# A change to a kernel

A Trainium2 kernel in Tile. Each change is traced through the code before it is run; then its result is given, and at the end why.

## The inputs

From the reference program:

~~~python
D_MODEL = 1024
BATCH = 1
SEQ = 256
DEPTH = 2
BLOCK = 128
EPS = 1e-6
ML_HEADS = 4
ML_HEAD_DIM = 128
ML_WIDTH = ML_HEADS * ML_HEAD_DIM
ML_CONV = 4
SG_GROUPS = 4
SG_GROUP_DIM = 128
SG_WIDTH = SG_GROUPS * SG_GROUP_DIM
FOX_HEADS = 4
FOX_HEAD_DIM = 128
FOX_WIDTH = FOX_HEADS * FOX_HEAD_DIM
DIFF_HEADS = 4
DIFF_QK_DIM = 64
DIFF_V_DIM = 128
DIFF_WIDTH = DIFF_HEADS * DIFF_V_DIM
ROPE_THETA = 500000.0
ROPE_DIMS = DIFF_QK_DIM // 4
D_FF = 2816
N_EXPERTS = 8
TOP_K = 2
D_FF_EXPERT = 3584
EVEN_SPLITS = (ML_WIDTH, ML_WIDTH, ML_WIDTH, ML_WIDTH, 2 * ML_HEADS, SG_WIDTH, SG_WIDTH)
ODD_SPLITS = (FOX_WIDTH, FOX_WIDTH, FOX_WIDTH, FOX_HEADS,
              DIFF_HEADS * 2 * DIFF_QK_DIM, DIFF_HEADS * 2 * DIFF_QK_DIM, DIFF_WIDTH)
EVEN_PROJ = sum(EVEN_SPLITS)
ODD_PROJ = sum(ODD_SPLITS)
kernel_name = "hybrid_mlstm_gmlp_fox_diff_moe"
~~~

The reference program's inputs, by name, type and shape:

~~~text
x: float32 [1, 256, 1024]
even_norm_mix: float32 [1, 1024]
even_w_in: float32 [1, 1024, 3080]
even_ml_conv_w: float32 [1, 4, 1024]
even_ml_conv_b: float32 [1, 1024]
even_ml_gate_b: float32 [1, 2, 4]
even_ml_norm_g: float32 [1, 512]
even_sg_norm_g: float32 [1, 512]
even_sg_w: float32 [1, 4, 128, 128]
even_sg_b: float32 [1, 4, 128]
even_w_out: float32 [1, 1024, 1024]
even_norm_ffn: float32 [1, 1024]
ffn_w_gate_up: float32 [1, 1024, 5632]
ffn_w_down: float32 [1, 2816, 1024]
odd_norm_mix: float32 [1, 1024]
odd_w_in: float32 [1, 1024, 3076]
odd_fox_f_b: float32 [1, 4]
odd_diff_lambda: float32 [1, 4, 64]
odd_diff_norm_g: float32 [1, 128]
odd_w_out: float32 [1, 1024, 1024]
odd_norm_ffn: float32 [1, 1024]
moe_w_router: float32 [1, 1024, 8]
moe_w_gate_up: float32 [1, 8, 1024, 7168]
moe_w_down: float32 [1, 8, 3584, 1024]
final_norm: float32 [1024]
~~~

## The kernel

This version passes the check below. Parts that the changes do not touch are left out, as marked.

~~~python
import math
from contextlib import ExitStack, contextmanager
import numpy as np
import concourse.bass as bass
import concourse.tile as tile
from concourse import mybir
from concourse._compat import with_exitstack
F32 = mybir.dt.float32
F32R = mybir.dt.float32r
BF16 = mybir.dt.bfloat16
I32 = mybir.dt.int32
AF = mybir.ActivationFunctionType
OP = mybir.AluOpType
AX = mybir.AxisListType
PSUM = bass.MemoryType.PSUM
D = 1024
S = 256
H = 4
EPS = 1e-6
DFF = 2816
NE = 8
# ... lines 22 to 32 stand in the diff
C_CONVW = 32
C_CONVB = 64
C_SGB = 72
C_MLG = 76
C_DNG = 80
C_GI = 81
C_GF = 82
C_FF = 83
C_COS = 84
C_SIN = 100
N_CONST = 116
@with_exitstack
def body(ctx: ExitStack, tc: tile.TileContext, x_in, cst_in, lam_in, sgg_in, sgw_in, eg_in, fg_in, wr_in, fin_in,
         ew_s, ew_t, ew_o, ff_gu, ff_d, ow_s, ow_t, ow_o, moe_gu, moe_d, out):
    nc = tc.nc
    PE, ACT, DVE, POOL, SP = nc.tensor, nc.scalar, nc.vector, nc.gpsimd, nc.sync
    const = ctx.enter_context(tc.tile_pool(name="const", bufs=1))
    main = ctx.enter_context(tc.tile_pool(name="main", bufs=1))
    hl_p = ctx.enter_context(tc.tile_pool(name="hl", bufs=HL_BUFS))
    raw_p = ctx.enter_context(tc.tile_pool(name="raw", bufs=1))
    pre_stack = ctx.enter_context(ExitStack())
    pre = pre_stack.enter_context(tc.tile_pool(name="pre", bufs=1, side="right"))
    ring = [(raw_p, f"raw{i}") for i in range(RAW_BUFS)]
    spare = [ring.pop() for _ in range(SPARE)]
    def more_slots(n):
        p = ctx.enter_context(tc.tile_pool(name=f"raw_{len(ring)}", bufs=1, reuse_waits="tile"))
        ring.extend((p, f"raw{len(ring)}") for _ in range(n))
    def take(shape, dt, keep=False):
        p, name = slot = ring.pop(0)
        if not keep:
            ring.append(slot)
        r = p.tile(shape, dt, name=name)
        return (r, slot) if keep else r
    def load(*srcs):
        r, slot = take([128, 1024], F32, keep=True)
        n = 1024 // len(srcs)
        for i, src in enumerate(srcs):
            SP.dma_start(r[:, i * n:(i + 1) * n], src)
        return r, slot
    def split(half, cuts=1):
        r, slot = half
        hi = hl_p.tile([128, 1024], F32R, name="whi")
        p, name = spare[0]
        lo = p.tile([128, 1024], F32R, name=name)
        ring.append(spare.pop(0))
        spare.append(slot)
        n = 1024 // cuts
        for i in range(0, 1024, n):
# ... lines 81 to 98 stand in the diff
                hi, lo, done = split(raw, cuts)
            n = 2048 // k
            for i in range(k // 2):
                tiles.append((hi[:, i * n:(i + 1) * n], lo[:, i * n:(i + 1) * n]))
        if log is not None:
            log.append(done)
        return tiles
    def mm3(o, a, b, first, last):
# ... lines 107 to 112 stand in the diff
        return pair[0][:, k, sl], pair[1][:, k, sl]
    TS = (slice(0, 128), slice(128, 256))
    NS = (slice(0, 512), slice(512, 1024))
    cst = const.tile([128, N_CONST], F32, name="cst")
    ACT.dma_start(cst, cst_in)
    x_sb, x_slots = zip(*(take([128, D], F32, keep=True) for _ in range(2)))
    w0 = []
    for n in range(2):
        for t in range(2):
            SP.dma_start(x_sb[t][:, NS[n]], x_in[:, t, NS[n]])
        w0.append(load(ew_s[0][n]))
# ... lines 124 to 126 left out
    POOL.memset(ident, 0.0)
    POOL.affine_select(ident, ident, pattern=[[-1, 128]], base=0, channel_multiplier=1,
                       compare_op=OP.not_equal, fill=1.0)
    ones = const.tile([128, 128], F32, name="ones")
    DVE.memset(ones, 1.0)
    mhalf = const.tile([128, 8], F32, name="mhalf")
    ACT.activation(mhalf, ones[:, :8], AF.Copy, scale=-0.5)
# ... lines 134 to 136 left out
    POOL.affine_select(sel, ones[:4, None, :128].to_broadcast([4, 4, 128]), pattern=[[-1, 4], [0, 128]], base=0,
                       channel_multiplier=1, compare_op=OP.is_equal, fill=0.0)
    def junk(n, pool=pre):
        return pool.tile([128, 512], BF16, name="junk")[:, :n]
    def rms_scale(pool, ss, n, name, w, gain=1.0):
        ms = pool.tile([128, w], F32, name=name + "_ms")
        DVE.tensor_scalar(ms, ss, 1.0 / n, EPS, op0=OP.mult, op1=OP.add)
        r = pool.tile([128, w], F32, name=name + "_r")
        POOL.tensor_tensor(r, ms, mhalf[:, :w], op=OP.pow)
        if gain != 1.0:
            r2 = pool.tile([128, w], F32, name=name + "_r2")
            DVE.tensor_scalar(r2, r, gain, None, op0=OP.mult)
            return r2
        return r
    def scale_split(p, g, dst, k0, t):
        f = pre.tile([128, 4, 128], F32, name="ssplit", bufs=2)
        scaled = DVE.tensor_mul(f, p, g[:, :, None].to_broadcast([128, 4, 128]))
        hi, lo = (d[:, k0:k0 + 4, TS[t]] for d in dst)
        return scaled, ACT.activation(hi, f, AF.Copy), DVE.tensor_sub(lo, f, hi.bitcast(F32))
    @contextmanager
    def behind(*instructions):
        with ExitStack() as st:
            for i in instructions:
                st.enter_context(tc.issue_after(i.ins))
            yield
    class Norm:
        def __init__(self, psum, idx):
            self.psum, self.idx, self.n = psum, idx, 0
            self.hT = (main.tile([128, 8, 256], F32R, name="hTh"), main.tile([128, 8, 256], F32R, name="hTl"))
            self.ss = pre.tile([128, 2, 2], F32, name="nss", bufs=2)
        def half(self, t, n, added=None, mm=None):
# ... lines 168 to 170 left out
        def turn(self, t, n):
            xs = x_sb[t][:, NS[n]]
            p = self.psum.tile([128, 4, 128], F32, name="wk")
            for k in range(4):
                transpose(p[:, k], xs[:, k * 128:(k + 1) * 128])
            c0 = C_NORM + 8 * self.idx + 4 * n
            self.last = scale_split(p, cst[:, c0:c0 + 4], self.hT, 4 * n, t)
            if (t, n) != (1, 0):
                self.square(t, n)
# ... lines 180 to 198 left out
    def split_T(psum, y, dst, k0, t, scale=None):
        p = psum.tile([128, 4, 128], F32, name="wk")
# ... lines 201 to 208 left out
    def proj_tok(hT, src0, src1, psum, t_outer=False):
        acc = [psum.tile([128, 512], F32, name="acc") for _ in range(2)]
        w = []
        for kg, src in enumerate((src0, src1)):
# ... lines 213 to 222 left out
    def proj_chan(hT, src, psum, tag="acc", mid=None, **kw):
        acc = [psum.tile([128, 256], F32, name=tag) for _ in range(2)]
# ... lines 225 to 232 left out
    def gate_weights(pool, raw, width, groups):
        hi, lo = (pool.tile([128, 8, width], F32R, name=n) for n in ("gwh", "gwl"))
# ... lines 235 to 240 left out
    def gate_proj(gw, hT, psum, mid=None):
        g = psum.tile([gw[0].shape[2], 256], F32, name="wk")
# ... lines 243 to 250 left out
        ACT.activation(az, az, AF.Exp, scale=-1.0)
        ACT.activation(az, az, AF.Ln, bias=1.0)
        lf = pool.tile([n, 256], F32, name="lsf")
        DVE.tensor_scalar(lf, z, bias, 0.0, op0=OP.add, op1=OP.min)
        DVE.tensor_sub(lf, lf, az)
        return lf
    def x_add(acc, t, n):
        xs = x_sb[t][:, NS[n]]
        return DVE.tensor_add(xs, acc, xs)
    def out_proj(yT, src, psum, done):
        acc = [[psum.tile([128, 512], F32, name="acc") for _ in range(2)] for _ in range(2)]
# ... lines 262 to 268 left out
        for t in range(2):
            for n in range(2):
                for k in range(4, 8):
                    mm = mm3(acc[t][n], cols(yT, k, TS[t]), (w[k][0][:, NS[n]], w[k][1][:, NS[n]]), False, k == 7)
                with behind(*wait):
                    added = x_add(acc[t][n], t, n)
                wait = done(t, n, added, mm) or ()
    def even_mixer(psum, pool, nm):
        hT = nm.hT
        qk = []
        for i in range(4):
            if i == 0:
                acc = proj_chan(hT, None, psum, after=nm.lasts, loaded=w0, cuts=2)
                nm.bcast()
            else:
                with behind(*nm.last):
                    acc = proj_chan(hT, ew_s[i], psum)
# ... lines 286 to 327 left out
        ACT.activation(fl_r, fl_r, AF.Exp, scale=-1.0)
        va = [pool.tile([128, 4, 129], F32, name=f"va{t}") for t in range(2)]
        acc = proj_tok(hT, ew_t[0], ew_t[1], psum)
        for t in range(2):
            DVE.memset(va[t][:, :, 128:129], 1.0)
            ACT.activation(va[t][:, :, 0:128], acc[t].rearrange("p (h d) -> p h d", h=4), AF.Copy,
                           scale=nm.r[:, t:t + 1])
        cp = psum.tile([128, 2, 3, 4], F32, name="wk")
# ... lines 336 to 345 left out
            mp = psum.tile([128, 4, 128], F32, name="wk")
# ... lines 347 to 354 left out
        kp = psum.tile([128, 4, 128], F32, name="wk")
# ... lines 356 to 361 left out
            c_ps = psum.tile([128, 2, 129], F32, name="wk")
# ... lines 363 to 368 left out
            sp = psum.tile([128, 4, 128], F32, name="wk")
# ... lines 370 to 375 left out
                n_ps = psum.tile([128, 2, 129], F32, name="wk")
# ... lines 377 to 382 left out
                    i_ps = psum.tile([128, 2, 129], F32, name="wk")
# ... lines 384 to 404 left out
        POOL.affine_select(sgm, sgm, pattern=[[0, 4], [1, 128]], base=0, channel_multiplier=-1,
                           compare_op=OP.is_ge, fill=0.0)
        sgg = pool.tile([128, 512], F32, name="sgg")
        SP.dma_start(sgg, sgg_in.to_broadcast([128, 512]))
        acc = proj_tok(hT, ew_t[2], ew_t[3], psum)
# ... lines 410 to 418 left out
            mp = psum.tile([128, 4, 128], F32, name="wk")
# ... lines 420 to 425 left out
        yT = (main.tile([128, 8, 256], F32R, name="yTh"), main.tile([128, 8, 256], F32R, name="yTl"))
        acc = proj_tok(hT, ew_t[4], ew_t[5], psum)
# ... lines 428 to 436 left out
        acc = proj_tok(hT, ew_t[6], ew_t[7], psum, t_outer=True)
# ... lines 438 to 444 left out
    def ffn(psum, pool, nm, done):
        hT = nm.hT
        acc = None
        NP = DFF // 256
        acts = {}
        def up(p):
            a = (pool.tile([128, 2, 256], F32R, name="ah", bufs=3), pool.tile([128, 2, 256], F32R, name="al", bufs=3))
            gu = []
# ... lines 453 to 456 left out
            for i in range(2):
                g, u = gu.pop(0) if gu else proj_chan(hT, ff_gu[2 * p + i], psum, "wk")
                gs = pool.tile([128, 256], F32, name="gs", bufs=2)
# ... lines 460 to 462 left out
                at = pool.tile([128, 256], F32, name="at", bufs=2)
# ... lines 464 to 468 left out
        def down(p):
            w = split_block(ff_d[p], 2)
            a = acts.pop(p)
            for k in range(2):
                for t in range(2):
                    for n in range(2):
                        mm3(acc[t][n], cols(a, k, TS[t]), (w[k][0][:, NS[n]], w[k][1][:, NS[n]]),
                            p == 0 and k == 0, False)
# ... lines 477 to 487 left out
        for p in range(NP):
            up(p)
            if p == 1:
                acc = [[psum.tile([128, 512], F32, name="acc") for _ in range(2)] for _ in range(2)]
# ... lines 492 to 494 left out
    def odd_mixer(psum, nm, release):
        hT = nm.hT
        stack = [ExitStack() for _ in range(3)]
        late, mid, pool = (st.enter_context(tc.tile_pool(name=n, bufs=1, side="right"))
# ... lines 499 to 504 left out
        after = [(nm.last[1], nm.added)]
# ... lines 506 to 508 left out
        for i in range(4):
            with behind(*(nm.last if i else ())):
                acc = proj_chan(hT, ow_s[i], psum, after=None if i else after)
# ... lines 512 to 548 left out
        def softmax_rows(lp, nk, n):
            lg = mid.tile([128, n, 256], F32, name="lg", bufs=3)
            mx = mid.tile([128, n], F32, name="mx", bufs=2)
            nm_ = mid.tile([128, n], F32, name="nm", bufs=2)
            sm = mid.tile([128, n], F32, name="sm", bufs=3)
# ... lines 554 to 563 left out
            p = psum.tile([128, 2, 128], F32, name="wk")
# ... lines 565 to 570 left out
        for t in range(2):
            nk = 128 * (t + 1)
            for hh in range(2):
                lp = psum.tile([128, 2, 256], F32, name="wk")
# ... lines 575 to 585 left out
        for i in range(2):
            acc = proj_tok(hT, ow_t[2 * i], ow_t[2 * i + 1], psum)
            d = mid.tile([128, 4, 256], F32, name=f"dT{i}")
            for t in range(2):
# ... lines 590 to 593 left out
                pr = mid.tile([128, 4, 8, 8], F32, name="pr", bufs=2)
# ... lines 595 to 600 left out
                p = psum.tile([128, 4, 128], F32, name="wk")
# ... lines 602 to 606 left out
        for t in range(2):
            nk = 128 * (t + 1)
            for hh in range(2):
                sm = []
                for j in range(2):
                    js = slice(64 * j, 64 * j + 64)
                    lp = psum.tile([128, 2, 256], F32, name="wk")
                    for i in range(2):
                        h = 2 * hh + i
                        PE.matmul(lp[:, i, :nk], dT[0][js, h, TS[t]], dT[1][js, h, :nk], start=True, stop=True)
                    sm.append(softmax_rows(lp, nk, 2))
                (pe0, rs0), (pe1, rs1) = sm
                r1 = mid.tile([128, 2], F32, name="r1", bufs=2)
                DVE.tensor_scalar(r1, rs1, nlam, None, op0=OP.mult)
                for i in range(2):
                    pd = pe0[:, i, :nk]
                    DVE.tensor_scalar(pd, pd, rs0[:, i:i + 1], None, op0=OP.mult)
                    DVE.scalar_tensor_tensor(pd, pe1[:, i, :nk], r1[:, i:i + 1], pd, op0=OP.mult, op1=OP.add)
# ... lines 625 to 627 left out
        yT = (main.tile([128, 8, 256], F32R, name="yTh"), main.tile([128, 8, 256], F32R, name="yTl"))
        def values(i, name, t_outer):
            acc = proj_tok(hT, ow_t[2 * i], ow_t[2 * i + 1], psum, t_outer)
            v = []
            for t in range(2):
                vt = late.tile([128, 4, 128], F32, name="val", bufs=3)
                ACT.activation(vt, acc[t].rearrange("p (h d) -> p h d", h=4), AF.Copy, scale=nm.r[:, t:t + 1])
                v.append(vt)
            return v
        def pv(P, v, t):
            o = psum.tile([128, 4, 128], F32, name="wk")
            for h in range(4):
                for b in range(t + 1):
                    PE.matmul(o[:, h], P[t, h][:, b], v[b][:, h], start=b == 0, stop=b == t)
            return o
        v = values(2, "fv", False)
        for t in range(2):
            o = pv(foxP, v, t)
            y = late.tile([128, 512], F32, name="t512", bufs=3)
            for hh in range(2):
                DVE.tensor_mul(y[:, hh * 256:(hh + 1) * 256].rearrange("p (h d) -> p h d", h=2), o[:, 2 * hh:2 * hh + 2],
                               foxR[t, hh][:, :, None].to_broadcast([128, 2, 128]))
            split_T(psum, y, yT, 0, t)
        v = values(3, "dv", True)
        for t in range(2):
            o = pv(dP, v, t)
            ss = late.tile([128, 4], F32, name="dss", bufs=2)
            for h in range(4):
                ACT.activation(junk(128), o[:, h], AF.Square, accum_out=ss[:, h:h + 1])
            r = rms_scale(late, ss, 128, "d", 4, 1.0 - LAMBDA_INIT)
            y = late.tile([128, 512], F32, name="t512", bufs=3)
            DVE.tensor_mul(y.rearrange("p (h d) -> p h d", h=4), o, r[:, :, None].to_broadcast([128, 4, 128]))
            split_T(psum, y, yT, 4, t, cst[:, C_DNG:C_DNG + 1].to_broadcast([128, 4]))
        stack[0].close()
        return yT
# ... lines 663 to 672 stand in the diff
            POOL.affine_select(self.tri, ones, pattern=[[1, 128]], base=0, channel_multiplier=-1,
                               compare_op=OP.is_gt, fill=0.0)
            self.hh = main.tile([128, 2, D], F32R, name="hTh")
            self.hl = main.tile([128, 2, D], F32R, name="hTl")
            self.gr = pool.tile([128, 2, 8, 2], F32, name="gr")
            self.selm = pool.tile([128, 2, 8], F32, name="selm")
            self.pos = pool.tile([128, 2, 8], F32, name="pos")
            self.ss = pool.tile([128, 2, 2], F32, name="rss")
            bank = psum.tile([128, 2, 128], F32, name="acc")
# ... lines 682 to 687 stand in the diff
                self.split(t, n)
                if n == 1:
                    with behind(self.split_done):
                        return self.rank(0),
            elif n == 0:
                self.position(0)
                self.oh = self.one_hot(0, 0)
                self.split(t, n)
                return self.marked,
            else:
                with behind(mm):
                    a = self.transposed(1, 0)
                turned = [self.copied[0]]
                self.early = [self.squared, added]
                with behind(*self.copied):
                    b = self.transposed(1, 1)
                turned += [self.copied[0]]
# ... lines 705 to 711 stand in the diff
                self.split(1, 1)
                with behind(self.split_done):
                    self.rank(1)
                with behind(last, filled):
                    last = self.busy(3)
                with behind(last):
# ... lines 718 to 725 stand in the diff
                i = PE.matmul(self.spare, ones, ones, start=True, stop=True)
            return i
        def transposed(self, t, n):
            p = self.psum.tile([128, 4, 128], F32, name="wk")
            for k in range(4):
                i = transpose(p[:, k], x_sb[t][:, 512 * n + k * 128:512 * n + (k + 1) * 128])
            xT = self.rt.tile([128, 4, 128], F32, name="xT", bufs=2)
            self.copied = [i, ACT.activation(xT, p, AF.Copy)]
            return xT
        def logits(self, t, n, xT):
            for k in range(4):
                i = PE.matmul(self.lp[t], xT[:, k], wr[:, 4 * n + k], start=n == 0 and k == 0,
                              stop=n == 1 and k == 3)
            return i
        def split(self, t, n):
            xs = x_sb[t][:, NS[n]]
            with behind(self.copied[1]):
# ... lines 743 to 761 stand in the diff
            last = PE.matmul(pp[:, t], self.tri, self.selm[:, t], start=True, stop=t == 0)
            if t:
# ... lines 764 to 784 stand in the diff
            lg, lr = rt.tile([128, 2, 8], F32, name="rl2"), self.lg
            for t in range(2):
                DVE.tensor_scalar(lg[:, t], lr[:, t], r[:, t:t + 1], None, op0=OP.mult)
            mx = rt.tile([128, 2], F32, name="rmx")
            DVE.reduce_max(mx, lg, axis=AX.X)
            DVE.tensor_sub(lg, lg, mx[:, :, None].to_broadcast([128, 2, 8]))
            ACT.activation(lg, lg, AF.Exp)
            DVE.tensor_mul(lg, lg, self.selm)
# ... lines 793 to 993 stand in the diff
        ss = pool.tile([128, 2, 2], F32, name="fss")
        ms = pool.tile([128, 2], F32, name="fms")
        r = pool.tile([128, 2], F32, name="fr")
        xf = [tmp[:, NS[t]] for t in range(2)]
        o = [pool.tile([128, 512], F32, name=n) for n in ("ah", "al")]
        for t in range(2):
            ACT.activation(junk, x_sb[t][:, NS[0]], AF.Square, accum_out=ss[:, t, 0:1])
            DVE.tensor_scalar(ms[:, t:t + 1], ss[:, t, 0:1], 1.0 / D, EPS, op0=OP.mult, op1=OP.add)
            POOL.tensor_mul(xf[t], x_sb[t][:, NS[0]], fbc[:, NS[0]])
        ACT.activation(junk, x_sb[0][:, NS[1]], AF.Square, accum_out=ss[:, 0, 1:2])
        x1 = x_sb[1][:, NS[1]]
        last = DVE.scalar_tensor_tensor(o[1], x1, 1.0, x1, op0=OP.mult, op1=OP.mult, accum_out=ss[:, 1, 1:2])
        for t in range(2):
            POOL.tensor_scalar(ms[:, t:t + 1], ss[:, t, 1:2], 1.0 / D, ms[:, t:t + 1], op0=OP.mult, op1=OP.add)
            POOL.tensor_tensor(r[:, t:t + 1], ms[:, t:t + 1], mhalf[:, 0:1], op=OP.pow)
        for t in range(2):
            rows = out[t * 128:(t + 1) * 128]
            ACT.activation(xf[t], xf[t], AF.Copy, scale=r[:, t:t + 1])
            ACT.dma_start(rows[:, NS[0]], xf[t])
            with behind(last):
                DVE.scalar_tensor_tensor(o[t], x_sb[t][:, NS[1]], r[:, t:t + 1], fbc[:, NS[1]], op0=OP.mult, op1=OP.mult)
            SP.dma_start(rows[:, NS[1]], o[t])
    def release(stage):
        more_slots(SLOTS[stage])
    with tc.tile_pool(name="psA", bufs=4, space=PSUM) as psum:
        nm = Norm(psum, 0)
        nm.lasts = []
        for n in range(2):
            for t in range(2):
                nm.turn(t, n)
            nm.lasts.append(nm.last)
        nm.square(1, 0)
        with behind(*nm.last):
            nm.scales()
        with tc.tile_pool(name="even", bufs=1, side="right") as pool:
            yT = even_mixer(psum, pool, nm)
        nm = Norm(psum, 1)
        out_proj(yT, ew_o, psum, nm.half)
        with tc.tile_pool(name="ffn", bufs=1, side="right") as pool:
            nm2 = Norm(psum, 2)
            ffn(psum, pool, nm, nm2.half)
        yT = odd_mixer(psum, nm2, release)
        pre_stack.close()
        moe = ctx.enter_context(tc.tile_pool(name="moe", bufs=1, side="right"))
        with tc.tile_pool(name="rt", bufs=1, side="right") as rt_p:
            with behind(*nm2.last):
                rt = Router(psum, moe, rt_p)
            release(2)
            out_proj(yT, ow_o, psum, rt.half)
    ring.extend(x_slots)
    psum = ctx.enter_context(tc.tile_pool(name="psB", bufs=1, space=PSUM, reuse_waits="tile"))
    class Ps:
        def tile(self, shape, dt, name):
            return psum.tile(shape, dt, name=name, bufs={"tr": 2, "gu": 4}.get(name, 1))
# ... lines 1048 to 1058 stand in the diff
    return w.reshape(2, 2, 2, 128, n, 512).transpose(4, 0, 1, 3, 2, 5).reshape(2 * n, 2, 128, 1024)
def _k8(w):
    n = w.shape[1] // 256
    return w.reshape(2, 4, 128, n, 256).transpose(3, 0, 2, 1, 4).reshape(n, 2, 128, 1024)
def _k2(w):
    return w.reshape(w.shape[0] // 256, 2, 128, 1024)
def _lay(i):
    f = np.float32
    a = {}
    a["x"] = i["x"].reshape(2, 128, D).transpose(1, 0, 2)
    cst = np.zeros((128, N_CONST), f)
# ... lines 1070 to 1080 left out
    ang = np.arange(S, dtype=f)[:, None] * inv[None, :]
# ... lines 1082 to 1101 left out
    a["moe_gu"] = i["moe_w_gate_up"][0].reshape(NE, 2, 2, 2, 128, 2, NJ, 512).transpose(
        0, 6, 5, 1, 2, 4, 3, 7).reshape(NE, NJ, 2, 2, 2, 128, 1024)
    a["moe_d"] = i["moe_w_down"][0].reshape(NE, 14, 2, 128, 1024)
    return a
def kernel(**inputs):
# ... lines 1107 to 1112 left out
    for name, a in _lay({k: np.asarray(v) for k, v in inputs.items()}).items():
        a = np.ascontiguousarray(a)
        arrays[f"in_{name}_dram"] = a
        args.append(nc.dram_tensor(f"in_{name}_dram", a.shape, _mybir.dt.from_np(a.dtype), kind="ExternalInput").ap())
    args.append(nc.dram_tensor("out_0_dram", (S, D), _mybir.dt.from_np(np.dtype("float32")),
# ... lines 1118 to 1122 left out
~~~

## The check

Each version is built for the chip and then run in the instruction-level simulator with its race detector on. The run must end, and the outputs must be finite and agree with the reference within bounds. A version can fail by a data race, a semaphore race, a deadlock, NaN or inf, wrong values, a read of memory that it has not written, or a refusal by the build. The simulator fills memory that was never written with NaN and refuses most reads of bytes that still belong to an earlier tile. Tile gives a tile its slot at its first write; tiles of one tag take their slots in the order in which the code first writes them, while other ready work may be reordered; a deadlock over slots is found when the kernel is built. The race detector takes semaphore waits and drains, with what follows from them, as order. Queue order serves between TensorE's matmuls and transposes, except in the row-tile case below; on another engine it does not order a compute instruction's write after an earlier compute instruction's read, whatever the distance. It also counts as data races, when nothing orders them, two engines on one PSUM bank and 32-partition quadrant, reads included; two matmuls from different row tiles of one tiling mode into one bank and quadrant; and two Pool instructions in which different Q7 cores both read or both write the same 16 partitions, the cores being counted from each operand's start partition. A wait on an engine's compute instruction covers its earlier compute instructions. Most reads of SBUF or PSUM bytes last written under another tensor's name are refused, padding included.

## Change 1, to the kernel above

~~~diff
--- before.py
+++ after.py
@@ -22,11 +22,12 @@
 DFE = 3584
 NJ = DFE // 512
 CAP = 128
+NARROW = 64
 NEG = -1.0e30
 HL_BUFS = 6
 RAW_BUFS = 16
 SPARE = 2
-SLOTS = (6, 6, 7)
+SLOTS = (6, 6, 6)
 LOOKAHEAD = 2
 LAMBDA_INIT = 0.8 - 0.6 * math.exp(-0.3 * 1)
 C_NORM = 0
@@ -81,18 +82,15 @@
             done = (ACT.activation(hi[:, i:i + n], r[:, i:i + n], AF.Copy),
                     DVE.tensor_sub(lo[:, i:i + n], r[:, i:i + n], hi[:, i:i + n].bitcast(F32)))
         return hi, lo, done
-    def split_cols(srcs):
-        raws = [[load(*(src[k, :, NS[n]] for k in range(2))) for src in srcs] for n in range(2)]
+    def whole_block(src, k):
         tiles = []
-        for half in raws:
-            tiles.append([])
-            for raw in half:
-                hi, lo, done = split(raw, 2)
-                tiles[-1] += [(hi[:, NS[k]], lo[:, NS[k]]) for k in range(2)]
-        return tiles, done
+        for h in range(2):
+            r = take([128, 1024], F32)
+            SP.dma_start(r, src[h])
+            n = 2048 // k
+            tiles += [r[:, i * n:(i + 1) * n] for i in range(k // 2)]
+        return tiles
     def split_block(src, k, after=None, loaded=None, cuts=1, log=None):
-        if k == 0:
-            return split_cols(src)
         tiles = []
         for h, raw in enumerate(loaded or [load(src[h]) for h in range(2)]):
             with behind(*(after[h] if after else ())):
@@ -107,6 +105,8 @@
         PE.matmul(o, a[0], b[0], start=first, stop=False)
         PE.matmul(o, a[0], b[1], start=False, stop=False)
         return PE.matmul(o, a[1], b[0], start=False, stop=last)
+    def mm64(o, half, a, b, first, last):
+        return PE.matmul(o[64 * half:64 * half + 64], a, b, start=first, stop=last)
     def transpose(o, i, n=128):
         return PE.transpose(o, i, ident[:n, :n])
     def cols(pair, k, sl):
@@ -663,10 +663,10 @@
     class Router:
         def __init__(self, psum, pool, rt):
             self.psum, self.pool, self.rt, self.n = psum, pool, rt, 0
-            self.slots = pool.tile([128, 128], F32, name="slots")
-            self.number_slots(0)
+            self.slots = pool.tile([128, 2, 128], F32, name="slots")
+            self.number_slots(0, 0)
             DVE.tensor_mul(wr, wr, cst[:, C_NORM + 24:C_NORM + 32, None].to_broadcast([128, 8, 8]))
-            self.low = rt.tile([128, 8, 8], F32, name="low")
+            self.low = pool.tile([128, 8, 8], F32, name="low")
             POOL.affine_select(self.low, ones[:, None, :8].to_broadcast([128, 8, 8]), pattern=[[1, 8], [-1, 8]],
                                base=0, channel_multiplier=0, compare_op=OP.is_gt, fill=0.0)
             self.tri = rt.tile([128, 128], F32, name="tri")
@@ -682,6 +682,11 @@
             self.spare, lp = bank[:, 1], bank[:, 0].rearrange("p (a b) -> p a b", b=8)
             self.lp, self.pp = [lp[:, t] for t in range(2)], lp[:, 2:4]
             self.lg = pool.tile([128, 2, 8], F32, name="rlg")
+            self.iota = pool.tile([128, 8], F32, name="iota")
+            POOL.iota(self.iota, pattern=[[1, 8]], base=0, channel_multiplier=0, allow_small_or_imprecise_dtypes=True)
+            self.places = pool.tile([128, 8], F32, name="places")
+            POOL.iota(self.places, pattern=[[1, 4], [4, 2]], base=0, channel_multiplier=0,
+                      allow_small_or_imprecise_dtypes=True)
         def half(self, t, n, added, mm):
             if t == 0:
                 self.logits(t, n, self.transposed(t, n))
@@ -705,7 +710,7 @@
                 with behind(*self.copied):
                     self.logits(1, 0, a)
                     last = self.logits(1, 1, b)
-                self.xp = [self.psum.tile([128, 256], F32, name=n) for n in ["wk"] * 4 + ["acc"] * 3]
+                self.xp = [self.psum.tile([128, 128], F32, name=n) for n in ["wk"] * 4 + ["acc"] * 3]
                 for k, p in enumerate(self.xp):
                     with behind(turned[k >= 3]):
                         filled = self.gather(k, p, self.oh, 0)
@@ -718,8 +723,11 @@
                     last = self.position(1)
                 with behind(last):
                     self.busy(1)
-        def number_slots(self, half):
-            POOL.iota(self.slots, pattern=[[1, 128]], base=128 * half, channel_multiplier=0,
+        def number_slots(self, wide, narrow):
+            POOL.iota(self.slots[:, 0], pattern=[[1, 128]], base=wide, channel_multiplier=0,
+                      allow_small_or_imprecise_dtypes=True)
+            pattern = [[1, 128]] if narrow else [[0, 2], [1, NARROW]]
+            POOL.iota(self.slots[:, 1], pattern=pattern, base=narrow, channel_multiplier=0,
                       allow_small_or_imprecise_dtypes=True)
         def busy(self, n):
             for _ in range(n):
@@ -743,19 +751,21 @@
                 ACT.activation(self.hh[:, t, NS[n]], xs, AF.Copy)
                 self.squared = ACT.activation(junk(512, self.rt), xs, AF.Square, accum_out=self.ss[:, n, t:t + 1])
             self.split_done = DVE.tensor_sub(self.hl[:, t, NS[n]], xs, self.hh[:, t, NS[n]].bitcast(F32))
-        def rank(self, t):
-            rt, lg = self.rt, self.lg[:, t]
-            DVE.tensor_copy(lg, self.lp[t])
-            other = lg[:, None, :].to_broadcast([128, 8, 8])
-            own = lg[:, :, None].to_broadcast([128, 8, 8])
-            gt = rt.tile([128, 8, 8], F32, name="gt", bufs=2)
-            eq = rt.tile([128, 8, 8], F32, name="eq", bufs=2)
+        def ranked(self, pool, out, v):
+            other = v[:, None, :].to_broadcast([128, 8, 8])
+            own = v[:, :, None].to_broadcast([128, 8, 8])
+            gt = pool.tile([128, 8, 8], F32, name="gt", bufs=2)
+            eq = pool.tile([128, 8, 8], F32, name="eq", bufs=2)
             DVE.tensor_tensor(eq, other, own, op=OP.is_equal)
             DVE.tensor_tensor(gt, other, own, op=OP.is_gt)
             DVE.tensor_mul(eq, eq, self.low)
             DVE.tensor_add(gt, gt, eq)
+            DVE.reduce_sum(out, gt, axis=AX.X)
+        def rank(self, t):
+            rt, lg = self.rt, self.lg[:, t]
+            DVE.tensor_copy(lg, self.lp[t])
             rank = rt.tile([128, 8], F32, name="rank", bufs=2)
-            DVE.reduce_sum(rank, gt, axis=AX.X)
+            self.ranked(rt, rank, lg)
             return DVE.tensor_scalar(self.selm[:, t], rank, 1.5, None, op0=OP.is_lt)
         def position(self, t):
             pp = self.pp
@@ -764,21 +774,20 @@
                 last = PE.matmul(pp[:, t], ones[:, :128], self.selm[:, 0], start=False, stop=True)
             DVE.tensor_copy(self.pos[:, t], pp[:, t])
             return last
-        def one_hot(self, ep, t, oh=None):
+        def one_hot(self, i, t, oh=None):
             if oh is None:
-                oh = self.pool.tile([128, 2, 2, 128], F32R, name="oh")
-            for i in range(2):
-                e = 2 * ep + i
-                self.marked = DVE.tensor_scalar(oh[:, t, i], self.slots, self.pos[:, t, e:e + 1],
-                                                self.selm[:, t, e:e + 1], op0=OP.is_equal, op1=OP.mult)
+                oh = self.pool.tile([128, 2, 128], F32R, name="oh", bufs=2)
+            pos, selm = (self.pos, self.selm) if i == 0 else (self.pos_p, self.selm_p)
+            self.marked = DVE.tensor_scalar(oh[:, t], self.slots[:, i % 2], pos[:, t, i:i + 1],
+                                            selm[:, t, i:i + 1], op0=OP.is_equal, op1=OP.mult)
             return oh
         def gather(self, k, p, oh, t):
             for src in (self.hh, self.hl):
-                i = PE.matmul(p, src[:, t, k * 128:(k + 1) * 128], oh[:, t].rearrange("p a b -> p (a b)"),
+                i = PE.matmul(p, src[:, t, k * 128:(k + 1) * 128], oh[:, t, :p.shape[-1]],
                               start=t == 0 and src is self.hh, stop=t == 1 and src is self.hl)
             return i
         def gates(self):
-            rt, gr = self.pool, self.gr
+            rt = self.pool
             s = rt.tile([128, 2], F32, name="rsum")
             DVE.tensor_add(s, self.ss[:, 0], self.ss[:, 1])
             r = rms_scale(rt, s, D, "r", 2)
@@ -793,201 +802,264 @@
             sm = rt.tile([128, 2], F32, name="rsm")
             DVE.reduce_sum(sm, lg, axis=AX.X)
             DVE.reciprocal(sm, sm)
-            DVE.tensor_mul(gr[:, :, :, 0], lg, sm[:, :, None].to_broadcast([128, 2, 8]))
-            DVE.tensor_copy(gr[:, :, :, 1], r[:, :, None].to_broadcast([128, 2, 8]))
-            cm = rt.tile([128, 9], F32, name="cm")
-            DVE.tensor_add(cm[:, :8], self.pos[:, 1], self.selm[:, 1])
-            DVE.reduce_max(cm[:, 8:], cm[:, :8], axis=AX.X)
-            self.cnt = rt.tile([128, 1], I32, name="cnt")
-            DVE.tensor_copy(self.cnt, cm[:, 8:])
-    def experts(psum, pool, rt, half, first=False):
+            DVE.tensor_mul(lg, lg, sm[:, :, None].to_broadcast([128, 2, 8]))
+            DVE.tensor_copy(self.gr[:, :, 0, 0], lg[:, :, 0])
+            DVE.tensor_copy(self.gr[:, :, :, 1], r[:, :, None].to_broadcast([128, 2, 8]))
+            self.gate = lg
+        def order(self, psum):
+            pool = self.pool
+            p = psum.tile([128, 8], F32, name="tr")
+            for t in range(2):
+                PE.matmul(p, ones, self.selm[:, t], start=t == 0, stop=t == 1)
+            n = pool.tile([128, 2, 8], F32, name="count")
+            DVE.tensor_copy(n[:, 0], p)
+            DVE.tensor_copy(n[:, 1], p)
+            DVE.memset(n[:, 1, 0:1], 4.0 * S)
+            rank = pool.tile([128, 8], F32, name="erank")
+            self.ranked(pool, rank, n[:, 1])
+            over = pool.tile([128, 8], F32, name="over")
+            DVE.tensor_scalar(over, rank, 3.5, float(CAP - NARROW), op0=OP.is_gt, op1=OP.mult)
+            DVE.tensor_add(over, over, n[:, 0])
+            most = pool.tile([128, 1], F32, name="most")
+            DVE.reduce_max(most, over, axis=AX.X)
+            self.full = pool.tile([128, 1], I32, name="full")
+            DVE.tensor_copy(self.full, most)
+            has = pool.tile([128, 8, 8], F32, name="has")
+            DVE.tensor_tensor(has, rank[:, None, :].to_broadcast([128, 8, 8]),
+                              self.places[:, :, None].to_broadcast([128, 8, 8]), op=OP.is_equal)
+            pr = pool.tile([128, 8, 8], F32, name="gt", bufs=2)
+            DVE.tensor_mul(pr, has, self.iota[:, None, :].to_broadcast([128, 8, 8]))
+            idf = pool.tile([128, 8], F32, name="idf")
+            DVE.reduce_sum(idf, pr, axis=AX.X)
+            self.ids = pool.tile([128, 8], I32, name="ids")
+            DVE.tensor_copy(self.ids, idf)
+            self.pos_p = pool.tile([128, 2, 8], F32, name="pos_p")
+            self.selm_p = pool.tile([128, 2, 8], F32, name="selm_p")
+            for src, dst in ((self.pos, self.pos_p), (self.selm, self.selm_p), (self.gate, self.gr[:, :, :, 0])):
+                for t in range(2):
+                    pr = pool.tile([128, 8, 8], F32, name="gt", bufs=2)
+                    DVE.tensor_mul(pr, has, src[:, t, None, :].to_broadcast([128, 8, 8]))
+                    DVE.reduce_sum(dst[:, t], pr, axis=AX.X)
+    def experts(psum, pool, rt, first=False):
         nonlocal x_sb
-        X, OH, G, ACTS, Y = {}, {}, {}, {}, {}
-        steps = [(e, j) for e in range(NE) for j in range(NJ)]
+        OH, G, X, ACTS, Y = {}, {}, {}, {}, {}
+        narrow = [first and i % 2 == 1 for i in range(NE)]
+        steps = [(i, j) for i in range(NE) for j in range(NJ)]
+        ids = {0: 0}
         blocks = []
-        for i in range(len(steps) + 1):
-            if i < len(steps):
-                blocks += [(moe_gu[steps[i] + (gu, kg)], 4) for gu in range(2) for kg in range(2)]
-            if i:
-                e, j = steps[i - 1]
-                blocks += [(moe_d[e, 2 * j + b], 2) for b in range(2)]
-        blocks[-2:] = [([src for src, _ in blocks[-2:]], 0)]
+        for s in range(len(steps) + 1):
+            if s < len(steps):
+                i, j = steps[s]
+                order = [(gu, kg) for gu in range(2) for kg in range(2)]
+                if narrow[i]:
+                    order = [(gu, kg) for kg in range(2) for gu in range(2)]
+                blocks += [(i, moe_gu, (j, gu, kg), 4) for gu, kg in order]
+            if s:
+                i, j = steps[s - 1]
+                blocks += [(i, moe_d, (2 * j + b,), 2) for b in range(2)]
         ready, log, used = [], [], []
         def after_split(n):
             i = len(used) + n - 1
             return behind(*(log[i] if 0 <= i < len(log) else ()))
+        def prepare(**kw):
+            i, weights, at, k = blocks.pop(0)
+            if i not in ids:
+                ids[i] = nc.values_load(rt.ids[0:1, i:i + 1], engines=(SP.engine,), min_val=0, max_val=NE - 1)
+            src = weights[(ids[i],) + at]
+            if narrow[i]:
+                log.append(())
+                ready.append(whole_block(src, k))
+            else:
+                ready.append(split_block(src, k, log=log, **kw))
         def run_ahead():
             while blocks and len(ready) <= LOOKAHEAD:
-                ready.append(split_block(*blocks.pop(0), log=log, cuts=1 + (len(blocks) < 3)))
+                prepare()
         def next_block():
             run_ahead()
             used.append(0)
             return ready.pop(0)
-        def one_hot(ep, start=0):
+        def one_hot(i, start=0):
             for t in range(start, 2):
-                OH[ep] = rt.one_hot(ep, t, rt.oh if t else None)
-                rt.oh = OH[ep]
-        def gather(ep, begun=()):
-            xt = [main.tile([128, 8, 256], F32R, name=n) for n in ("yTh", "yTl")]
-            ps = {}
+                OH[i] = rt.one_hot(i, t, rt.oh if t else None)
+                rt.oh = OH[i]
+        def gather(i, begun=()):
+            n = NARROW if narrow[i] else 128
+            if narrow[i]:
+                xt = [pool.tile([128, 8, n], F32, name="xw")]
+            else:
+                xt = [main.tile([128, 8, n], F32R, name=name) for name in ("yTh", "yTl")]
             for k in range(8):
                 if k < len(begun):
-                    ps[k] = begun[k]
-                elif k not in ps:
-                    p = psum.tile([128, 2, 256], F32, name="gu" if ep == 0 and k in (2, 4) else "tr")
-                    ps[k], ps[k + 1] = p[:, 0], p[:, 1]
+                    p = begun[k]
+                else:
+                    if k % 4 == 0 or k == len(begun):
+                        bank = psum.tile([128, 4, n], F32, name="tr")
+                    p = bank[:, k % 4]
                 for t in range(1 if k < len(begun) else 0, 2):
-                    rt.gather(k, ps[k], OH[ep], t)
+                    rt.gather(k, p, OH[i], t)
                 g = cst[:, C_NORM + 24 + k:C_NORM + 25 + k]
-                ACT.activation(xt[0][:, k], ps[k], AF.Copy, scale=g)
-                last = DVE.scalar_tensor_tensor(xt[1][:, k], ps[k], g, xt[0][:, k].bitcast(F32),
-                                                op0=OP.mult, op1=OP.subtract)
-            X[ep] = xt
+                last = ACT.activation(xt[0][:, k], p, AF.Copy, scale=g)
+                if not narrow[i]:
+                    last = DVE.scalar_tensor_tensor(xt[1][:, k], p, g, xt[0][:, k].bitcast(F32),
+                                                    op0=OP.mult, op1=OP.subtract)
+            X[i] = xt
             return last
-        def slot_scales(ep):
-            p = psum.tile([128, 2, 2], F32, name="tr")
-            g = pool.tile([128, 2, 2], F32, name="gs", bufs=2)
-            for i in range(2):
-                for t in range(2):
-                    PE.matmul(p[:, i], OH[ep][:, t, i].bitcast(F32), rt.gr[:, t, 2 * ep + i], start=t == 0, stop=t == 1)
-            DVE.tensor_copy(g, p)
-            for i in range(2):
-                G[2 * ep + i] = g[:, i]
-        def back(ep):
-            oh = OH.pop(ep)
-            p = psum.tile([128, 2, 2, 128], F32, name="tr")
-            for i in range(2):
-                for t in range(2):
-                    transpose(p[:, i, t], oh[:, t, i].bitcast(F32))
-            ACT.activation(rt.ot, p, AF.Copy)
-        def gate_up(e, j):
-            xt = X[e // 2]
-            es = TS[e % 2]
-            ps = []
-            for gu in range(2):
+        def slot_scales(i):
+            p = psum.tile([128, 2], F32, name="tr")
+            G[i] = pool.tile([128, 2], F32, name="gs", bufs=2)
+            for t in range(2):
+                PE.matmul(p, OH[i][:, t].bitcast(F32), rt.gr[:, t, i], start=t == 0, stop=t == 1)
+            DVE.tensor_copy(G[i], p)
+        def back(i):
+            oh = OH.pop(i)
+            p = psum.tile([128, 2, 128], F32, name="tr")
+            for t in range(2):
+                transpose(p[:, t], oh[:, t].bitcast(F32))
+            ACT.activation(rt.ot[:, i % 2], p, AF.Copy)
+        def gate_up(i, j):
+            xt, ps = X[i], []
+            if narrow[i]:
+                p = psum.tile([128, 512], F32, name="gu")
+                ps.append(p)
+                for kg in range(2):
+                    w = [next_block(), next_block()]
+                    for k in range(4):
+                        kk = kg * 4 + k
+                        for gu in range(2):
+                            mm64(p, gu, xt[0][:, kk], w[gu][k], kk == 0, kk == 7)
+            for gu in range(0 if narrow[i] else 2):
                 p = psum.tile([128, 512], F32, name="gu")
                 for kg in range(2):
                     w = next_block()
                     for k in range(4):
                         kk = kg * 4 + k
-                        mm3(p, cols(xt, kk, es), w[k], kk == 0, kk == 7)
+                        mm3(p, cols(xt, kk, slice(0, 128)), w[k], kk == 0, kk == 7)
                     if (gu, kg) == (0, 0):
                         for f in late:
                             f()
                         late.clear()
                 ps.append(p)
-            if (e, j) == (0, 0):
-                late.append(lambda: (slot_scales(0), activate(e, j, ps), turn(e, j)))
+            if (i, j) == (0, 0):
+                late.append(lambda: (slot_scales(0), activate(i, j, ps), turn(i, j)))
             else:
-                if e % 2 == 0 and j == 0:
-                    slot_scales(e // 2)
-                activate(e, j, ps)
-        def activate(e, j, ps):
-            r = G[e][:, 1:2]
+                if j == 0:
+                    slot_scales(i)
+                activate(i, j, ps)
+        def activate(i, j, ps):
+            r = G[i][:, 1:2]
             at = pool.tile([128, 512], F32, name="at")
-            with after_split(0):
-                ACT.activation(at, ps[0], AF.Silu, scale=r)
-            with after_split(1):
-                DVE.scalar_tensor_tensor(at, ps[1], r, at, op0=OP.mult, op1=OP.mult)
-            ACTS[e, j] = at
+            if narrow[i]:
+                p, lower, upper = ps[0], slice(0, NARROW), slice(NARROW, 128)
+                with after_split(0):
+                    ACT.activation(at[upper], p[lower], AF.Silu, scale=r[lower])
+                with after_split(1):
+                    DVE.scalar_tensor_tensor(at[lower], p[upper], r[upper], at[upper], op0=OP.mult, op1=OP.mult)
+            else:
+                with after_split(0):
+                    ACT.activation(at, ps[0], AF.Silu, scale=r)
+                with after_split(1):
+                    DVE.scalar_tensor_tensor(at, ps[1], r, at, op0=OP.mult, op1=OP.mult)
+            ACTS[i, j] = at
         late = []
-        def turn(e, j):
-            at = ACTS[e, j]
-            tp = psum.tile([128, 4, 128], F32, name="tr")
+        def turn(i, j):
+            at = ACTS[i, j]
+            n = NARROW if narrow[i] else 128
+            tp = psum.tile([128, 4, n], F32, name="tr")
             for k in range(4):
-                transpose(tp[:, k], at[:, k * 128:(k + 1) * 128])
-            if (e, j) == steps[-1]:
-                a = take([128, 2, 4, 128], F32R)
-                a = [a[:, 0], a[:, 1]]
+                transpose(tp[:, k], at[:n, k * 128:(k + 1) * 128], n)
+            if narrow[i]:
+                a = [pool.tile([128, 4, n], F32, name="ah")]
+                with after_split(1):
+                    ACT.activation(a[0], tp, AF.Copy)
             else:
-                a = [pool.tile([128, 4, 128], F32R, name=n) for n in ("ah", "al")]
-            with after_split(1):
-                ACT.activation(a[0], tp, AF.Copy)
-                DVE.tensor_sub(a[1], tp, a[0].bitcast(F32))
-            ACTS[e, j] = a
-        def down(e, j):
+                a = [pool.tile([128, 4, n], F32R, name=name) for name in ("ah", "al")]
+                with after_split(1):
+                    ACT.activation(a[0], tp, AF.Copy)
+                    DVE.tensor_sub(a[1], tp, a[0].bitcast(F32))
+            ACTS[i, j] = a
+        def down(i, j):
             if j == 0:
-                Y[e] = [psum.tile([128, 512], F32, name=f"dn{n}") for n in range(2)]
-            a = ACTS.pop((e, j))
+                Y[i] = [psum.tile([128, 512], F32, name=f"dn{n}") for n in range(1 if narrow[i] else 2)]
+            a = ACTS.pop((i, j))
             last = j == NJ - 1
-            if (e, j) == steps[-1]:
-                w, done = next_block()
-                y = []
-                for n in range(2):
-                    for k in range(4):
-                        mm = mm3(Y[e][n], cols(a, k, slice(0, 128)), w[n][k], False, k == 3)
-                    with behind(*done):
-                        y.append(gated(e, n))
-                with behind(mm):
-                    scatter(e, 0, y[0])
-                scatter(e, 1, y[1])
-                return
             for b in range(2):
                 w = next_block()
                 order = [(k, n) for k in range(2) for n in range(2)]
-                if last and b == 1:
+                if last and b == 1 and not narrow[i]:
                     order = [(k, n) for n in range(2) for k in range(2)]
                 for k, n in order:
-                    mm3(Y[e][n], cols(a, 2 * b + k, slice(0, 128)), (w[k][0][:, NS[n]], w[k][1][:, NS[n]]),
-                        j == 0 and b == 0 and k == 0, last and b == 1 and k == 1)
-            if last:
+                    start, stop = j == 0 and b == 0 and k == 0, last and b == 1 and k == 1
+                    if narrow[i]:
+                        mm64(Y[i][0], n, a[0][:, 2 * b + k], w[k][:, NS[n]], start, stop)
+                    else:
+                        mm3(Y[i][n], cols(a, 2 * b + k, slice(0, 128)), (w[k][0][:, NS[n]], w[k][1][:, NS[n]]),
+                            start, stop)
+            if last and narrow[i]:
+                scatter_narrow(i)
+            elif last:
                 for n in range(2):
-                    scatter(e, n, gated(e, n))
-        def gated(e, n):
-            if e == NE - 1:
-                y = take([128, 2, 512], F32R)
-                y = y[:, 0], y[:, 1]
-            else:
-                y = [pool.tile([128, 4, 128], F32R, name=i).rearrange("p k n -> p (k n)") for i in ("ah", "al")]
-            g = G[e][:, 0:1]
-            ACT.activation(y[0], Y[e][n], AF.Copy, scale=g)
-            DVE.scalar_tensor_tensor(y[1], Y[e][n], g, y[0].bitcast(F32), op0=OP.mult, op1=OP.subtract)
+                    scatter(i, n, gated(i, n))
+        def gated(i, n):
+            y = [pool.tile([128, 4, 128], F32R, name=name).rearrange("p k n -> p (k n)") for name in ("ah", "al")]
+            g = G[i][:, 0:1]
+            ACT.activation(y[0], Y[i][n], AF.Copy, scale=g)
+            DVE.scalar_tensor_tensor(y[1], Y[i][n], g, y[0].bitcast(F32), op0=OP.mult, op1=OP.subtract)
             return y
-        def scatter(e, n, y):
+        def scatter(i, n, y):
             for t in range(2):
-                p = psum.tile([128, 512], F32, name="gu" if e == NE - 1 else "tr")
-                PE.matmul(p, rt.ot[:, e % 2, t], y[0], start=True, stop=False)
-                PE.matmul(p, rt.ot[:, e % 2, t], y[1], start=False, stop=True)
+                p = psum.tile([128, 512], F32, name="tr")
+                PE.matmul(p, rt.ot[:, i % 2, t], y[0], start=True, stop=False)
+                PE.matmul(p, rt.ot[:, i % 2, t], y[1], start=False, stop=True)
                 x_add(p, t, n)
+        def scatter_narrow(i):
+            y = pool.tile([128, 512], F32, name="al")
+            ACT.activation(y, Y[i][0], AF.Copy, scale=G[i][:, 0:1])
+            ot = rt.ot[:, i % 2].bitcast(F32)
+            for t in range(2):
+                ps = [psum.tile([128, 512], F32, name="gu" if i == NE - 1 else "tr") for _ in range(2)]
+                for n in range(2):
+                    rows = slice(64 * n, 64 * n + 64)
+                    PE.matmul(ps[n], ot[rows, t], y[rows], start=True, stop=True)
+                for n in range(2):
+                    x_add(ps[n], t, n)
         prev = None
         if first:
-            ready.append(split_block(*blocks.pop(0), after=((), rt.early), log=log))
+            prepare(after=((), rt.early))
         else:
-            rt.number_slots(half)
-            ready.append(split_block(*blocks.pop(0), log=log))
+            rt.number_slots(CAP, NARROW)
+            prepare()
         one_hot(0, 1 if first else 0)
         last = gather(0, rt.xp if first else ())
         if first:
-            ready.append(split_block(*blocks.pop(0), after=([rt.marked], [last]), log=log))
+            prepare(after=([rt.marked], [last]))
             with behind(last):
                 rt.gates()
+                rt.order(psum)
                 run_ahead()
-        for e in range(NE):
+        for i in range(NE):
             for j in range(NJ):
-                gate_up(e, j)
-                if (e, j) == (0, NJ - 2) and first:
+                gate_up(i, j)
+                if (i, j) == (0, NJ - 2) and first:
                     rt.ot = take([128, 2, 2, 128], F32R, keep=True)[0]
                     x_sb = [take([128, D], F32, keep=True)[0] for _ in range(2)]
                     for t in range(2):
                         for n in range(2):
                             DVE.tensor_add(x_sb[t][:, NS[n]], rt.hh[:, t, NS[n]].bitcast(F32),
                                            rt.hl[:, t, NS[n]].bitcast(F32))
-                if e == NE - 1 and j == NJ - 2 and first:
+                if i == NE - 1 and j == NJ - 2 and first:
                     fin.extend(take([128, D], F32, keep=True)[0] for _ in range(2))
                     tc.keep_in_program_order(SP.dma_start(fin[0], fin_in.to_broadcast([128, D])))
-                if e % 2 == 0 and j == NJ - 2:
-                    back(e // 2)
-                if e % 2 == 1 and j == NJ - 3 and e + 1 < NE:
-                    one_hot((e + 1) // 2)
-                if e % 2 == 1 and j == NJ - 1 and e + 1 < NE:
-                    gather((e + 1) // 2)
+                if j == NJ - 2:
+                    back(i)
+                if j == NJ - 3 and i + 1 < NE:
+                    one_hot(i + 1)
+                if j == NJ - 1 and i + 1 < NE:
+                    gather(i + 1)
                 if prev is not None:
-                    if (e, j) == steps[-1]:
-                        turn(e, j)
                     down(*prev)
-                if (e, j) not in (steps[0], steps[-1]):
-                    turn(e, j)
-                prev = (e, j)
+                if (i, j) != steps[0]:
+                    turn(i, j)
+                prev = (i, j)
         down(*prev)
     def final_norm(psum, pool, fbc, tmp):
         junk = psum.tile([128, 512], F32, name="gu")
@@ -1048,11 +1120,11 @@
     ex = ctx.enter_context(tc.tile_pool(name="ex", bufs=1, side="right"))
     fin = []
     ps = Ps()
-    experts(ps, ex, rt, 0, True)
+    experts(ps, ex, rt, True)
     final_norm(ps, ex, *fin)
-    n_max = nc.values_load(rt.cnt[127:128, 0:1], min_val=0, max_val=S)
-    with tc.If(n_max > CAP):
-        experts(ps, ex, rt, 1)
+    fullest = nc.values_load(rt.full[0:1, 0:1], min_val=0, max_val=S + CAP)
+    with tc.If(fullest > CAP):
+        experts(ps, ex, rt)
         final_norm(ps, ex, *fin)
 def _k4(w):
     n = w.shape[1] // 512
~~~

### Trace

**Step 1. Hunks in order.**
- Constants: `NARROW = 64`; third `SLOTS` entry 7 → 6, one 4 KiB slot fewer.
- `split_cols` gone. `whole_block` takes two ring slots per block and keeps raw F32.
- `mm64`: one fp32 matmul into partitions `64*half` onwards.
- Router: `slots` [128,2,128]; `low` moved to the moe pool; `iota` and `places` new.
- `half`: `xp` tiles [128,128]. `number_slots(wide, narrow)` issues two iotas.
- `ranked` factored out. `one_hot` is per position, tag `oh` bufs 2; `gather` slices `oh`.
- `gates` loses `cm`/`cnt`; `order` adds counts, ranks, `ids`, `pos_p`, `selm_p` and rewrites `gr`.
- `experts`: odd positions narrow in the first pass; SP register loads of ids; new gather, gate_up, activate, turn, down, `scatter_narrow`.
- Tail: `fullest` from `rt.full`.

**Step 2. Space.** Moe gains: slots 512, low 256, iota/places 64, count 64, erank/over/most/full/idf/ids about 192, has 256, gt 512, eq 512, pos_p/selm_p 128, which is 2496, less cm/cnt 96: +2400. `oh` stays 2 × 1024. `ex` gains `xw` 2048: about 6208 → 8256. The printed `rt` tiles were 6976 (tri 512, xT 4096, junk 1024, gt/eq 1024, low 256, rank 64). The old peak over a common base is at least 6976. The new ex phase is −4096 + 2400 + 8256 = 6560, and the new rt phase is −4096 + 2400 + 6720. Both are below the old peak.

**Step 3. Ranking.** `low` is 1 where a > b, so ties resolve to distinct ranks 0..7. `DVE.memset(n[:, 1, 0:1], 4.0 * S)` writes 1024, above any count, so expert 0 has rank 0. `places` from `[[1,4],[4,2]]` is 0,4,1,5,2,6,3,7. Position 0 is expert 0, which agrees with `ids = {0: 0}` and with `one_hot(0)` using unpermuted `pos`. Odd positions hold ranks 4..7, the same set that gets +64 in `over`. Counts come from an all-ones matmul, so every partition has them, and `[0:1]` is a valid row for `full` and `ids`.

**Step 4. Is every token covered?** First pass: wide 0..127, narrow 0..63. If `full` > 128, the second pass uses wide 128..255 and odd positions `[[1,128]]` base 64, that is 64..191. Can a rank-4 expert hold more than 192? Ranks 1..4 all hold at least as much and the total is 512, so at most 128. Maximum `over` is at most 256 + 64, inside `max_val` 384.

**Step 5. The iota outputs.** `self.places` is [128,8] against counts 4×2, and `slots[:, 1]` is [128,128] against 2×64. Element counts agree (8, 128), both dense. Whether the builder demands equal shapes is not printed, and the Trainium skill does not say; no failure follows from the lines.

**Step 6. `gr` for position 0.** `gates` writes `gr[:, :, 0, 0]` and all r values; `order` rewrites column 0 of every position before `slot_scales(0)` is traced. Sums of one nonzero term are exact. All DVE, with Tile drawing the dependencies. `rt.gate`, `selm` and `pos` have earlier writers under the same names.

**Step 7. PSUM in gather.** Seven `xp` tiles carry t=0 partials, each in its own bank. At k=7, `k == len(begun)` makes a `tr` bank, after the seven copies are traced, so psB's reuse of psA banks has no cycle. Later, four [128,n] groups share a bank; group k finishes both t before k+1 starts, so a start clears only bits no longer needed. ACT and DVE reads of a bank are ordered with PE by Tile's bank tracking.

**Step 8. Narrow gate_up.** `xt[0][:, kk]` is K=128, M=64, F32; `w[gu][k]` is F32 [128,512]. Outputs sit at partitions 0 and 64 of one bank. Starts at kk=0 interleave across halves: could the gu=1 start clear gu=0's bits? The Trainium skill's PSUM page makes the zero region the bank × the written quadrants, so quadrants 0–1 and 2–3 are separate. Both use all rows, so no row-tile conflict. Block order is kg outer, gu inner, matching `w = [next_block(), next_block()]`.

**Step 9. activate, narrow.** Odd slot numbers are 0..63 twice, so both halves of G agree. ACT reads p[0:64] with r[0:64] into at[64:128]; DVE reads p[64:128], r[64:128], at[64:128] into at[0:64]. Its only SBUF tensor input is one, with its scalar in the same quadrant, so neither the two-SBUF-input hang nor a double PSUM read applies. `turn` reads only at[:64] with `ident[:64,:64]`, all written.

**Step 10. down and scatter_narrow.** Y rows 0–63 are columns 0–511, rows 64–127 the rest. `y` is F32 of 2048 bytes in `al`. The scatter uses row tiles 0 and 64, into which banks? `ps` holds two live `tr` tiles (bufs 2), hence distinct banks; at i=7 two of four `gu`. For t=1 each new tile waits for t=0's `x_add`, which waited for its matmul, so opposite row tiles cannot overlap in one bank.

**Step 11. Slot lifetimes.**
- `oh`: one_hot(i+1) at j=4, back(i) at j=5: two live, bufs 2.
- `gs`: G[i] is read at step (i+1,0) while G[i+1] exists: two.
- `ot[:, i%2]`: back(2) comes at (2,5), after scatter(0) at (1,0).
- `ah`: down(prev) is traced before turn; `yTh`/`yTl` and `xw`: gather(i+1) follows gate_up(i,6).
- `whi` bufs 6: normally 2 ready plus 1 in use is 6. In narrow gate_up four blocks are held, but two are raw: at (1,0) the ready pair is down(0,6), 4 `whi`.
- Ring: roughly two dozen slots against about eight held.

**Step 12. Block counting.** Each step takes 4 gate blocks and each prev 2 down blocks; `blocks` lists the same, and the trailing `down(*prev)` takes the last two. `log` gets one entry per block, `()` for narrow, so `after_split` indices stay aligned and point to already traced splits.

**Step 13. Dynamic ids.** `values_load(rt.ids[0:1, i:i+1], engines=(SP.engine,))` is first traced when block i=1 is prepared, long after `order`. Seven SP values per pass are used successively. The register limit is not shown. DRAM weights are only read, so dynamic addresses conflict with nothing.

**Step 14. Removed pieces.** The last-step column split, early turn and extra takes vanish with their own tiles; i=7 is narrow in pass one and takes the ordinary path in pass two. `final_norm`'s `ah`/`al` reuse follows the last readers.

**Step 15. Weighing.** No step leads to a failure. Residual risk is in the build: iota shapes and SP registers. The riskiest new access is the two row tiles of `scatter_narrow`, closed by `ps = [... for _ in range(2)]` giving two banks. The forecast is a pass.

Verdict before the run: it passes the check (chance of passing: 77 in 100).

### Result

The version passed the check. It also gave the right result on a Trainium2 chip.

## Why change 1 passed

A near version deadlocked:

~~~text
DeadlockException: Deadlock detected!
Tile oh_7997 (needed by I-7998, InstTensorScalarPtr from kernel.py::781) is waiting for a slot of tag 'oh' (without tag= or offset=, a tile's tag is its name) of pool 'moe' (bufs=2); all of that tag's slots are held by oh_6298, oh_7246.
Tile at_6646 (needed by I-6647, InstActivation from kernel.py::1016) is waiting for a slot of tag 'at' (without tag= or offset=, a tile's tag is its name) of pool 'ex' (bufs=1); all of that tag's slots are held by at_6611.
[cut]
~~~

From that version to this one:

~~~diff
--- before.py
+++ after.py
@@ -1013,5 +1013,5 @@
                 x_add(p, t, n)
         def scatter_narrow(i):
-            y = pool.tile([128, 512], F32, name="at")
+            y = pool.tile([128, 512], F32, name="al")
             ACT.activation(y, Y[i][0], AF.Copy, scale=G[i][:, 0:1])
             ot = rt.ot[:, i % 2].bitcast(F32)
~~~

The tight place is the copy of `Y` in `scatter_narrow`. `down(*prev)` for `(i, NJ-1)` is traced after `gate_up(i+1, 0)`, whose `activate` has just written an `at` tile, and before `turn(i+1, 0)` reads it. The message gives `at` `bufs=1`. In the near version `y` also took `at`: `at_6646`, needed by an InstActivation, waits for the slot held by `at_6611`. By the hunk's numbering, line 1016 is `ACT.activation(y, Y[i][0], AF.Copy, scale=G[i][:, 0:1])`, so `at_6646` is `y`. The `at` tile written just before it in code order is that of the next position's `activate`, so that is `at_6611`. The holder's reader, the transposes in `turn`, needs a `tr` tile that the code writes after the scatter's own `tr` tiles, and those need `y`. That closes the cycle. The waiting `oh_7997` is likely downstream of it.

`y = pool.tile([128, 512], F32, name="al")` avoids this. At that point the last `al` tile comes from `gated(i-1, 1)`, whose scatter was traced a whole position earlier, because a narrow `turn` writes only `ah`. The next `al` is written by the wide `turn(i+1, 0)`, traced after the scatter. For the last position none follows until `final_norm`. Both shapes take 2048 bytes per partition. The deciding rule, that one tag's slots go in code order and a cycle is found at build, comes from the stated check and the message.

The trace in hindsight. Slot lifetimes decided the case, yet step 11 walks `oh`, `gs`, `ot`, `ah` and `xw` and leaves out `at` and `al`; step 10 only notes that `y` is "in `al`". The actual risk was therefore not closed.

Step 10 is false where it says "For t=1 each new tile waits for t=0's `x_add`": at i=7 the tag is `gu` with 4 slots and two tiles per t, so t=1 need not wait for t=0. Distinct banks protect there.

The result settles the iota shape doubt of step 5 and the register doubt of step 13: the build accepted both. The chip run gave the right result. The deadlocked version never became a program.

To carry over. When a scratch tile borrows the tag of a single-slot tile in a software-pipelined loop, list which tile holds that slot at the borrowing write and check that its last reader is traced earlier, not after the borrower.
